# A change to a kernel

A Trainium2 kernel in Tile for eight cores. Each change is traced through the code before it is run; then its result is given, and at the end why.

## The inputs

From the reference program:

~~~python
D_MODEL = 1024
BATCH = 1
SEQ = 1024
DEPTH = 1
CHUNK = 128
SG_HEADS = 8
SG_WIDTH = D_MODEL
SG_HEAD_DIM = SG_WIDTH // SG_HEADS
CV_WIDTH = D_MODEL
CV_K = 31
FFN_DIM = 2816
FFN_K = 3
EPS = 1e-6
IN_COLS = 2 * SG_WIDTH + 2 * CV_WIDTH + 2 * D_MODEL
kernel_name = "hybrid_gmlp_conformer_convffn_encoder"
_drawn_inputs = setup_float32
def setup_float32(seed: int = 0) -> dict:
    key = jax.random.key(0)
    ks = jax.random.split(key, 20)
    f32 = jnp.float32
    L, D = DEPTH, D_MODEL
    def nrm(k, shape, scale):
        return jax.random.normal(k, shape, f32) * scale
    return {
        "x": jax.random.normal(ks[0], (BATCH, SEQ, D), f32),
        "norm1_g": 1.0 + nrm(ks[1], (L, D), 0.02),
        "w_in": nrm(ks[2], (L, D, IN_COLS), D ** -0.5),
        "sg_ln_g": 1.0 + nrm(ks[3], (L, SG_WIDTH), 0.02),
        "sg_ln_b": nrm(ks[4], (L, SG_WIDTH), 0.02),
        "sg_w": nrm(ks[5], (L, SG_HEADS, CHUNK, CHUNK), CHUNK ** -0.5),
        "sg_b": 1.0 + nrm(ks[6], (L, SG_HEADS, CHUNK), 0.1),
        "w_a_out": nrm(ks[7], (L, SG_WIDTH, D), SG_WIDTH ** -0.5),
        "cv_dw_w": nrm(ks[8], (L, CV_K, CV_WIDTH), CV_K ** -0.5),
        "cv_dw_b": nrm(ks[9], (L, CV_WIDTH), 0.02),
        "cv_ln_g": 1.0 + nrm(ks[10], (L, CV_WIDTH), 0.02),
        "cv_ln_b": nrm(ks[11], (L, CV_WIDTH), 0.02),
        "w_b_out": nrm(ks[12], (L, CV_WIDTH, D), CV_WIDTH ** -0.5),
        "w_o": nrm(ks[13], (L, D, D), D ** -0.5),
        "norm2_g": 1.0 + nrm(ks[14], (L, D), 0.02),
        "w_up": nrm(ks[15], (L, D, 2 * FFN_DIM), D ** -0.5),
        "ffn_dw_w": nrm(ks[16], (L, FFN_K, FFN_DIM), FFN_K ** -0.5),
        "ffn_dw_b": nrm(ks[17], (L, FFN_DIM), 0.02),
        "w_down": nrm(ks[18], (L, FFN_DIM, D), FFN_DIM ** -0.5),
        "final_g": 1.0 + nrm(ks[19], (D,), 0.02),
    }
def setup_float32(seed=0):
    import zlib
    import numpy as np
    out = dict(_drawn_inputs(seed))
    spreads = {}
    factors = {'norm1_g': 3.482,
     'sg_ln_g': 8.0,
     'sg_ln_b': 8.0,
     'cv_dw_b': 18.937,
     'cv_ln_g': 62.352,
     'cv_ln_b': 64.0,
     'norm2_g': 12.288,
     'ffn_dw_b': 16.894,
     'final_g': 8.047,
     'sg_b': 3.819}
    for name, (base, spread) in spreads.items():
        noise = np.random.default_rng([zlib.crc32(name.encode()), seed]).standard_normal(out[name].shape)
        drawn = base * np.exp(spread * noise) if base else spread * noise
        out[name] = __import__('jax').numpy.asarray(drawn.astype(out[name].dtype))
    for name, factor in factors.items():
        out[name] = (out[name] * factor).astype(out[name].dtype)
    return out
def setup_inputs():
    return {k: jnp.asarray(v).astype(jnp.bfloat16) for k, v in setup_float32(0).items()}
~~~

## The kernel

This version passes the check below.

~~~python
from contextlib import ExitStack
import concourse.bass as bass
import concourse.tile as tile
from concourse import mybir
from concourse.masks import make_identity
from concourse.replica_groups import get_cc_xor_peer_info
BF = mybir.dt.bfloat16
F32 = mybir.dt.float32
ACT = mybir.ActivationFunctionType
OP = mybir.AluOpType
ALL = ("core_a", "core_b", "hbm")
GROUPS = [list(range(8))]
P = 128
EPS = 1e-6
MB = [128, 128, 96]
def input_shard_spec():
    return {
        "cv_dw_w": (None, None, ALL),
        "cv_dw_b": (None, ALL),
        "ffn_dw_w": (None, None, ALL),
        "ffn_dw_b": (None, ALL),
        "x": (None, ALL, None),
        "w_down": (None, None, ("core_a", "core_b")),
        "final_g": (("core_a", "core_b"),),
    }
def kernel(tc: tile.TileContext, ins: dict, outs: list) -> None:
    nc = tc.nc
    out = outs[0]
    V, A, G, PE, SP = nc.vector, nc.scalar, nc.gpsimd, nc.tensor, nc.sync
    pid = SP.partition_id()
    with ExitStack() as ctx:
        sb = ctx.enter_context(tc.sbuf_pool(name="sb", bufs=1))
        ov = ctx.enter_context(tc.sbuf_pool(name="ov", bufs=1))
        rot = ctx.enter_context(tc.sbuf_pool(name="rot", bufs=2))
        ps = ctx.enter_context(tc.psum_pool(name="ps", bufs=6))
        pst = ctx.enter_context(tc.psum_pool(name="pst", bufs=2))
        ET = mybir.EngineType
        ctx.enter_context(tc.manual_schedule(engines={ET.PE, ET.Activation, ET.DVE, ET.SP, ET.Pool}))
        def after(dma, ins):
            tc.add_manual_dep(
                dma.ins,
                ins.ins.name,
                mybir.DependencyInfo(mybir.DependencyClass.Sync, mybir.DependencyReason.DATA),
                reason="pace",
            )
        def T(shape, dt, name):
            return sb.tile(list(shape), dt, name=name)
        def O(shape, dt, name, kb):
            return ov.tile(list(shape), dt, name=name, offset=int(kb * 1024))
        def MM(shape=(P, 512)):
            return ps.tile(list(shape), F32, tag="mm", name="mm")
        def TP():
            return pst.tile([P, 4, P], BF, tag="tp", name="tp")
        nrecv = T([P, 8, 1024], BF, "nrecv")
        uvrecv = T([P, 8, 256], BF, "uvrecv")
        grecv = T([P, 8, 256], BF, "grecv")
        crecv = T([P, 8, P], BF, "crecv")
        srecv = T([P, 8, 2], F32, "srecv")
        Rb = T([P, 8, P], F32, "Rb")
        arecv = {(b, t): T([P, 8, P], BF, f"arecv{b}{t}") for b in range(3) for t in range(4)}
        res = T([P, 4, 257], F32, "res")
        fin = T([P, 2, 8, 260], BF, "fin")
        wa, wb, wo = (T([P, 8, 1024], BF, n) for n in ("wa", "wb", "wo"))
        land = [fin[:, 0], fin[:, 1], wa[:, :, 0:260], wb[:, :, 0:260]]
        recvs = [t[:] for t in (nrecv, uvrecv, grecv, crecv, srecv, Rb, res, fin, *arecv.values())] + land[2:]
        w_in = ins["w_in"]
        xo = T([P, 1024], BF, "xo")
        for i in range(2):
            SP.dma_start(out=xo[:, i * 512 : (i + 1) * 512], in_=ins["x"][0, :, i * 512 : (i + 1) * 512])
        g1r = T([8, P], BF, "g1r")
        SP.dma_start(out=g1r[:], in_=ins["norm1_g"][0].rearrange("(k p) -> k p", p=P))
        win_ag = O([P, 8, 2, P], BF, "win_ag", 0)
        win_uv = O([P, 8, 256], BF, "win_uv", 4)
        win_gg = O([P, 8, 256], BF, "win_gg", 8)
        def wslice(c0, n, k0, k1):
            return w_in[0, k0 * P : k1 * P, bass.ds(pid * n + c0, n)].rearrange("(k p) c -> p k c", p=P)
        def load_ag(k0, gi):
            c0 = (2048, 3072)[gi]
            return SP.dma_start(out=win_ag[:, k0 : k0 + 4, gi, :], in_=wslice(c0, 128, k0, k0 + 4))
        load_ag(0, 1)
        load_ag(0, 0)
        load_ag(4, 1)
        taps = T([32, P], BF, "taps")
        G.memset(taps[:], 0.0)
        SP.dma_start(out=taps[0:31, :], in_=ins["cv_dw_w"][0])
        cvb = T([P, 1], BF, "cvb")
        SP.dma_start(out=cvb[:], in_=ins["cv_dw_b"].rearrange("o c -> c o"))
        warm = T([P, 512], BF, "warm")
        V.memset(warm[:], 0.0)
        wact = T([P, 1], F32, "wact")
        V.memset(wact[:], 0.0)
        A.activation(wact[:], wact[:], ACT.Sqrt)
        ident = T([P, P], BF, "ident")
        make_identity(nc, ident[:])
        mhalf = T([P, 1], F32, "mhalf")
        G.memset(mhalf[:], -0.5)
        epst = T([P, 1], F32, "epst")
        G.memset(epst[:], EPS)
        ones = T([P, P], BF, "ones")
        G.memset(ones[:], 1.0)
        identf = T([P, P], F32, "identf")
        V.tensor_copy(identf[:], ident[:])
        onesf = T([P, P], F32, "onesf")
        G.memset(onesf[:], 1.0)
        hT = O([P, 1056], BF, "hT", 26.5)
        G.memset(hT[:, 0:15], 0.0)
        G.memset(hT[:, 1039:1056], 0.0)
        def warmup(n):
            pm = MM()
            for _ in range(n):
                PE.matmul(pm[:], warm[:, 0:P], warm[:], start=True, stop=True)
        PIECES = [(0, 1), (1, 2), (2, 4), (4, 5), (5, 6), (6, 7), (7, 8)]
        nsems = len(PIECES) + 5 + 1 + 3 + 5 + 1 + 4
        with tc.collective(replica_groups=GROUPS, shared_outs=recvs, sems=nsems) as cc:
            sems = list(cc.sems)
            def send(dst, src, **kw):
                s = sems.pop()
                n = cc.remote_dma_broadcast_einops(dst, src, remote_sem=s, **kw)
                cc.wait_inc(s, n, acquire=[dst])
            def a2a(dst, src):
                send(dst, src, rearrange="R p S f -> S p R f")
            def ag(dst, src):
                send(dst, src, repeat="R p f -> S p R f")
            def rstd(ssq, n):
                t = rot.tile([P, 1], F32, name="rs_t")
                if n == 2:
                    G.tensor_scalar(t[:], ssq[:, 0:1], ssq[:, 1:2], EPS, OP.add, OP.add)
                else:
                    G.tensor_scalar(t[:], ssq[:, 0:1], EPS, None, OP.add)
                r = rot.tile([P, 1], F32, name="rs_r")
                G.tensor_tensor(r[:], t[:], mhalf[:], OP.pow)
                return r
            def sumsq(src, dst):
                junk = rot.tile([P, 512], BF, name="junk")
                j = junk[:] if len(src.shape) == 2 else junk[:].rearrange("p (q c) -> p q c", q=src.shape[1])
                A.activation(j, src, ACT.Square, scale=1.0 / 32, accum_out=dst)
            nsend = T([P, 8, P], BF, "nsend")
            nfl = nsend[:].rearrange("p a b -> p (a b)")
            def transposes(src, h):
                tp = TP()
                for k in range(4):
                    PE.transpose(tp[:, k, :], src[:, (h * 4 + k) * P : (h * 4 + k + 1) * P], ident[:])
                return tp
            def send_T(src, g, k0, k1):
                tp = TP()
                for k in range(k0, k1):
                    PE.transpose(tp[:, k - k0, :], src[:, k * P : (k + 1) * P], ident[:])
                return send_piece(tp, g, k0, k1)
            def send_piece(tp, g, k0, k1):
                e = V.tensor_tensor(
                    nsend[:, k0:k1, :],
                    tp[:, 0 : k1 - k0, :],
                    g[:, k0:k1].unsqueeze(2).to_broadcast([P, k1 - k0, P]),
                    OP.mult,
                )
                sl = slice(k0 * P, k1 * P)
                ag(nrecv[:, :, sl], nfl[:, sl])
                return e
            def send_row(r, dst):
                dg = rot.tile([P, P], F32, name="dg", bufs=1)
                V.tensor_scalar(dg[:], identf[:], r[:], None, OP.mult)
                pr = pst.tile([P, P], F32, tag="tp", name="pr")
                PE.matmul(pr[:], onesf[:], dg[:], start=True, stop=True)
                rs = rot.tile([P, P], F32, name="rs_row", bufs=1)
                e = V.tensor_copy(rs[:], pr[:])
                ag(dst[:], rs[:])
                return e
            nr = nrecv[:].rearrange("p r (k t) -> p r k t", k=8)
            warmup(6)
            pg = pst.tile([P, 8], BF, tag="tp", name="pg")
            PE.transpose(pg[:], g1r[:], ident[0:8, 0:8])
            warmup(2)
            ss1 = T([P, 4], F32, "ss1")
            for i in range(2):
                c = i * 512
                junk = rot.tile([P, 512], BF, name="junk")
                A.activation(
                    junk[:, 0:256], xo[:, c : c + 256], ACT.Square, scale=1.0 / 32, accum_out=ss1[:, 2 * i : 2 * i + 1]
                )
                junkv = rot.tile([P, 512], BF, name="junk")
                xv = xo[:, c + 256 : c + 512]
                V.scalar_tensor_tensor(
                    junkv[:, 0:256], xv, 1.0 / 1024, xv, OP.mult, OP.mult, accum_out=ss1[:, 2 * i + 1 : 2 * i + 2]
                )
            r1 = T([P, 1], F32, "r1")
            V.tensor_reduce(r1[:], ss1[:], mybir.AxisListType.X, OP.add)
            A.activation(r1[:], r1[:], ACT.Sqrt, bias=epst[:])
            V.reciprocal(r1[:], r1[:])
            dr = T([P, P], BF, "dr")
            V.tensor_scalar(dr[:], ident[:], r1[:], None, OP.mult)
            g1 = T([P, 8], F32, "g1")
            V.tensor_copy(g1[:], pg[:])
            A.activation(wact[:], mhalf[:], ACT.Gelu_apprx_tanh)
            for k0, k1 in PIECES:
                tp = pst.tile([P, 4, P], F32, tag="tp", name="tpx")
                for k in range(k0, k1):
                    PE.matmul(tp[:, k - k0, :], xo[:, k * P : (k + 1) * P], dr[:], start=True, stop=True)
                e = send_piece(tp, g1, k0, k1)
                if k0 == 1:
                    after(load_ag(4, 0), e)
            wsc = MM((P, 4, 8))
            for b in range(4):
                for j in range(4):
                    PE.matmul(
                        wsc[32 * j : 32 * j + 32, b, :],
                        taps[:, 32 * b : 32 * b + 32],
                        ident[0:32, 8 * j : 8 * j + 8],
                        start=True,
                        stop=True,
                        tile_position=(0, 32 * j),
                    )
            e4 = T([P, 32], BF, "e4")
            for j in range(4):
                G.tensor_copy(e4[32 * j : 32 * j + 32, :], ident[32 * j : 32 * j + 32, 32 * j : 32 * j + 32])
            cw = T([P, 32, 32], BF, "cw")
            V.scalar_tensor_tensor(
                cw[:],
                e4[:].unsqueeze(1).to_broadcast([P, 32, 32]),
                0.5,
                wsc[:].rearrange("p b i -> p (b i)").unsqueeze(2).to_broadcast([P, 32, 32]),
                OP.mult,
                OP.mult,
            )
            V.memset(fin[:], 0.0)
            warmup(1)
            agmm = []
            acc = {(gi, t): MM() for t in range(2) for gi in (1, 0)}
            for k in range(8):
                for (gi, t), pm in acc.items():
                    m = PE.matmul(
                        pm[:].rearrange("p (r t) -> p r t", r=4),
                        win_ag[:, k, gi, :],
                        nr[:, t * 4 : (t + 1) * 4, k, :],
                        start=(k == 0),
                        stop=(k == 7),
                    )
                    agmm.append(m)
            for k0 in (0, 4):
                d = SP.dma_start(out=win_uv[:, k0 : k0 + 4, :], in_=wslice(0, 256, k0, k0 + 4))
                if k0 == 0:
                    after(d, agmm[4])
            for k0 in (0, 4):
                d = SP.dma_start(out=win_gg[:, k0 : k0 + 4, :], in_=wslice(4096, 256, k0, k0 + 4))
            sgw = O([P, 8, P], BF, "sgw", 20.5)
            SP.dma_start(out=sgw[:], in_=ins["sg_w"][0].rearrange("h i j -> i h j"))
            sgb = T([P, 8], BF, "sgb")
            SP.dma_start(out=sgb[:], in_=ins["sg_b"][0].rearrange("h i -> i h"))
            gB, bB = O([P, 1024], BF, "gB", 22.5), O([P, 1024], BF, "bB", 24.5)
            SP.dma_start(out=gB[:], in_=ins["sg_ln_g"].broadcast_to([P, 1024]))
            SP.dma_start(out=bB[:], in_=ins["sg_ln_b"].broadcast_to([P, 1024]))
            cg, cb, g2 = (T([P, 8], BF, n) for n in ("cg", "cb", "g2"))
            for t, n in ((cg, "cv_ln_g"), (cb, "cv_ln_b"), (g2, "norm2_g")):
                SP.dma_start(out=t[:], in_=ins[n][0].rearrange("(k p) -> p k", p=P))
            def load_rows(w, name):
                v = ins[name][0].rearrange("(r p) c -> p r c", p=P)
                first = None
                for r in range(8):
                    for i in range(2):
                        sl = slice(i * 512, (i + 1) * 512)
                        d = SP.dma_start(out=w[:, r, sl], in_=v[:, r, sl])
                        first = first or d
                return first
            X = O([P, 4, 1032], BF, "X", 12)
            for t in range(2):
                tg = rot.tile([P, 512], BF, name="tg")
                A.activation(tg[:], acc[1, t][:], ACT.Tanh, scale=0.5)
                V.scalar_tensor_tensor(
                    hT[:, 15 + t * 512 : 15 + (t + 1) * 512], tg[:], 1.0, acc[0, t][:], OP.add, OP.mult
                )
            for j in range(4):
                for b in range(4):
                    (SP if b % 2 else G).dma_start(
                        out=X[32 * j : 32 * j + 32, b, 0:1031],
                        in_=hT[32 * b : 32 * b + 32, 8 * j : 8 * j + 1031],
                    )
            load_rows(wa, "w_a_out")
            load_rows(wb, "w_b_out")
            load_rows(wo, "w_o")
            wup = T([P, 8, 704], BF, "wup")
            for k0 in range(0, 8, 2):
                for i in range(2):
                    SP.dma_start(
                        out=wup[:, k0 : k0 + 2, i * 352 : (i + 1) * 352],
                        in_=ins["w_up"][0, k0 * P : (k0 + 2) * P, bass.ds(pid * 352 + i * 2816, 352)].rearrange(
                            "(k p) c -> p k c", p=P
                        ),
                    )
            fw, fb = T([P, 3, 3], BF, "fw"), T([P, 3], BF, "fb")
            G.memset(fw[:, 2, :], 0.0)
            G.memset(fb[:, 2:3], 0.0)
            for b in range(3):
                m = MB[b]
                SP.dma_start(out=fw[:m, b, :], in_=ins["ffn_dw_w"][0, :, b * P : b * P + m].rearrange("k c -> c k"))
                SP.dma_start(out=fb[:m, b : b + 1], in_=ins["ffn_dw_b"][:, b * P : b * P + m].rearrange("o c -> c o"))
            fg = T([P, 256], BF, "fg")
            SP.dma_start(out=fg[:], in_=ins["final_g"][:].unsqueeze(0).broadcast_to([P, 256]))
            wd = [T([P, 8, 256], BF, "wd0"), T([P, 8, 256], BF, "wd1"), None]
            wdv = ins["w_down"][0].rearrange("(r f) c -> f r c", r=8)
            def load_wd(b):
                ds = []
                for r in range(0, 8, 2):
                    ds.append(SP.dma_start(out=wd[b][: MB[b], r : r + 2, :], in_=wdv[b * P : b * P + MB[b], r : r + 2, :]))
                if b == 2:
                    for r in range(6):
                        c = 2 * P + 32 * (r % 3)
                        SP.dma_start(out=wd[2][96:128, r, :], in_=wdv[c : c + 32, 6 + r // 3, :])
                return ds[0]
            g2f = T([P, 8], F32, "g2f")
            V.tensor_copy(g2f[:], g2[:])
            fwf, fbf = T([P, 3, 3], F32, "fwf"), T([P, 3], F32, "fbf")
            sgbf = T([P, 8], F32, "sgbf")
            V.tensor_copy(sgbf[:], sgb[:])
            cgh, cbh = T([P, 8], F32, "cgh"), T([P, 8], F32, "cbh")
            V.tensor_scalar(cgh[:], cg[:], 0.5, None, OP.mult)
            V.tensor_scalar(cbh[:], cb[:], 0.5, None, OP.mult)
            def natural(w, c):
                pm = MM((P, 256))
                for k in range(8):
                    PE.matmul(pm[:], nr[:, c, k, :], w[:, k, :], start=(k == 0), stop=(k == 7))
                return pm
            uvsend = O([P, 8, 256], BF, "uvsend", 30.75)
            for c in range(8):
                A.activation(uvsend[:, c, :], natural(win_uv, c)[:], ACT.Gelu_apprx_tanh)
            a2a(uvrecv[:], uvsend[:])
            wsT = O([P, 8, P], BF, "wsT", 28.75)
            for h in range(2):
                tp = TP()
                for k in range(4):
                    PE.transpose(tp[:, k, :], sgw[:, h * 4 + k, :], ident[:])
                V.tensor_copy(wsT[:, h * 4 : h * 4 + 4, :], tp[:])
            csend, csq = T([P, 8, P], BF, "csend"), T([P, 8, P], BF, "csq")
            for t in range(2):
                pc = MM()
                for i in range(8):
                    for b in range(4):
                        PE.matmul(
                            pc[32 * b : 32 * b + 32, :],
                            cw[:, b * 8 + i, :],
                            X[:, b, i + t * 512 : i + t * 512 + 512],
                            start=(i == 0),
                            stop=(i == 7),
                            tile_position=(0, 32 * b),
                        )
                sl = slice(t * 4, t * 4 + 4)
                pv = pc[:].rearrange("p (s t) -> p s t", s=4)
                A.activation(csend[:, sl, :], pv, ACT.Identity, bias=cvb[:, 0:1])
                V.tensor_tensor(csq[:, sl, :], csend[:, sl, :], csend[:, sl, :], OP.mult)
            csem = sems.pop()
            to_all = "R p S f -> S p R f"
            cn_inc = cc.remote_dma_broadcast_einops(crecv[:], csend[:], remote_sem=csem, rearrange=to_all)
            gsend = O([P, 8, 256], BF, "gsend", 0)
            def gate(c):
                A.activation(gsend[:, c, :], natural(win_gg, c)[:], ACT.Tanh, scale=0.5)
            gate(0)
            pstat = MM((P, 8, 2))
            for s in range(8):
                PE.matmul(pstat[:, s, 0:1], csend[:, s, :], ones[:, 0:1], start=True, stop=True)
                PE.matmul(pstat[:, s, 1:2], csq[:, s, :], ones[:, 0:1], start=True, stop=True)
            ssend = T([P, 8, 2], F32, "ssend")
            V.tensor_copy(ssend[:], pstat[:])
            cn_inc += cc.remote_dma_broadcast_einops(srecv[:], ssend[:], remote_sem=csem, rearrange=to_all)
            cc.wait_inc(csem, cn_inc, acquire=[crecv[:], srecv[:]])
            gate(1)
            gate(2)
            gate(3)
            st, mv = T([P, 2, 6], F32, "st"), T([P, 2], F32, "mv")
            vr = uvrecv[:].rearrange("p a b -> p (a b)")
            for i in range(2):
                V.bn_stats(st[:, i, :], vr[:, 1024 + i * 512 : 1536 + i * 512])
            V.bn_aggr(mv[:], st[:])
            rv = rstd(mv[:, 1:2], 1)
            vn = O([P, 1024], BF, "vn", 4)
            V.tensor_scalar(vn[:], vr[:, 1024:2048], mv[:, 0:1], rv[:], OP.subtract, OP.mult)
            V.tensor_tensor(vn[:], vn[:], gB[:], OP.mult)
            V.tensor_tensor(vn[:], vn[:], bB[:], OP.add)
            gate(4)
            gate(5)
            sgu = O([P, 1024], BF, "sgu", 6)
            pmx = []
            for i in range(2):
                pm = MM()
                for j in range(4):
                    h = i * 4 + j
                    PE.matmul(
                        pm[:, j * P : (j + 1) * P], wsT[:, h, :], vn[:, h * P : (h + 1) * P], start=True, stop=True
                    )
                pmx.append(pm)
            tot, sm = T([P, 2], F32, "tot"), T([P, 4], F32, "sm")
            V.tensor_reduce(tot[:], srecv[:].rearrange("p r f -> p f r"), mybir.AxisListType.X, OP.add)
            V.tensor_scalar(sm[:, 0:2], tot[:], 1.0 / 1024, None, OP.mult)
            V.tensor_tensor(sm[:, 2:3], sm[:, 0:1], sm[:, 0:1], OP.mult)
            V.tensor_tensor(sm[:, 3:4], sm[:, 1:2], sm[:, 2:3], OP.subtract)
            V.tensor_scalar(sm[:, 3:4], sm[:, 3:4], 0.0, None, OP.max)
            rc = rstd(sm[:, 3:4], 1)
            for h in range(8):
                if h == 3:
                    dgs = T([P, 2, P], BF, "dgs")
                    V.tensor_scalar(dgs[:, 0, :], ident[:], rc[:], None, OP.mult)
                    V.tensor_scalar(dgs[:, 1, :], dgs[:, 0, :], sm[:, 0:1], None, OP.mult)
                sl = slice(h * P, (h + 1) * P)
                V.scalar_tensor_tensor(
                    sgu[:, sl], pmx[h // 4][:, (h % 4) * P : (h % 4 + 1) * P], sgbf[:, h : h + 1], vr[:, sl], OP.add, OP.mult
                )
            gate(6)
            gate(7)
            a2a(grecv[:], gsend[:])
            def evac(tp, dst, h, eng=V):
                if eng is A:
                    A.copy(dst[:, h * 4 : h * 4 + 4, :], tp[:])
                else:
                    V.tensor_copy(dst[:, h * 4 : h * 4 + 4, :], tp[:])
            sguT = O([P, 8, P], BF, "sguT", 14)
            evac(transposes(sgu, 0), sguT, 0, A)
            pb = MM((P, 2, P))
            PE.matmul(pb[:], ones[:], dgs[:], start=True, stop=True)
            rb = T([P, 2, P], BF, "rb")
            V.tensor_copy(rb[:], pb[:])
            evac(transposes(sgu, 1), sguT, 1, A)
            wd[2] = O([P, 8, 256], BF, "wd2", 0)
            def gated(pm, r, first, dst):
                V.scalar_tensor_tensor(dst, grecv[:, first + r, :], 1.0, pm, OP.add, OP.mult)
            pya = [MM(), MM()]
            for i, h in ((0, 0), (1, 0), (0, 1), (1, 1)):
                for r in range(h * 4, h * 4 + 4):
                    PE.matmul(
                        pya[i][:], sguT[:, r, :], wa[:, r, i * 512 : (i + 1) * 512], start=(r == 0), stop=(r == 7)
                    )
            cn, ct, cy = (O([P, 8, P], BF, n, kb) for n, kb in (("cn", 26.5), ("ct", 28.75), ("cy", 30.75)))
            sT = csq
            m1 = O([P, 1024], F32, "m1", 20.5)
            mg = vn
            mT = sguT
            for q in range(2):
                sl = slice(q * 4, q * 4 + 4)
                V.tensor_tensor(cn[:, sl, :], crecv[:, sl, :], rb[:, 0:1, :].to_broadcast([P, 4, P]), OP.mult)
                V.tensor_tensor(cn[:, sl, :], cn[:, sl, :], rb[:, 1:2, :].to_broadcast([P, 4, P]), OP.subtract)
                for r in range(q * 4, q * 4 + 4):
                    A.activation(ct[:, r, :], cn[:, r, :], ACT.Tanh, bias=cbh[:, r : r + 1], scale=cgh[:, r : r + 1])
                    G.tensor_scalar(cy[:, r, :], cn[:, r, :], cgh[:, r : r + 1], cbh[:, r : r + 1], OP.mult, OP.add)
            for q in range(2):
                for r in range(q * 4, q * 4 + 4, 2):
                    V.scalar_tensor_tensor(
                        sT[:, r : r + 2, :], ct[:, r : r + 2, :], 1.0, cy[:, r : r + 2, :], OP.add, OP.mult
                    )
                for r in (2 * q, 2 * q + 1):
                    gated(pya[q][:, (r % 2) * 256 : (r % 2 + 1) * 256], r, 0, m1[:, r * 256 : (r + 1) * 256])
            w2 = wup[:].rearrange("p k (two c) -> p k two c", two=2)
            w2a = O([P, 8, P], BF, "w2a", 32.75)
            G.tensor_copy(w2a[:, :, 0:96], w2[:, :, 0, 256:352])
            G.tensor_copy(w2a[:, :, 96:128], w2[:, :, 1, 320:352])
            pyb = [MM(), MM((P, 256)), MM((P, 256))]
            pho = [MM(), MM()]
            def wb_half():
                for r in range(8):
                    PE.matmul(pyb[0][:], sT[:, r, :], wb[:, r, 0:512], start=(r == 0), stop=(r == 7))
            def wb_quarter(q, r0, r1):
                for r in range(r0, r1):
                    PE.matmul(
                        pyb[q - 1][:],
                        sT[:, r, :],
                        wb[:, r, q * 256 : (q + 1) * 256],
                        start=(r == 0),
                        stop=(r == 7),
                    )
            def wo_mm(i, r0, r1):
                for r in range(r0, r1):
                    PE.matmul(
                        pho[i][:], mT[:, r, :], wo[:, r, i * 512 : (i + 1) * 512], start=(r == 0), stop=(r == 7)
                    )
            def merge(q):
                sl = slice(q * 256, (q + 1) * 256)
                m2 = rot.tile([P, 512], F32, name="f4", bufs=4)
                gated(pyb[0][:, q * 256 : (q + 1) * 256] if q < 2 else pyb[q - 1][:], q, 4, m2[:, 0:256])
                V.tensor_tensor(mg[:, sl], m2[:, 0:256], m1[:, sl], OP.add)
            def turn(q):
                tp = TP()
                for k in range(2):
                    PE.transpose(tp[:, k, :], mg[:, (q * 2 + k) * P : (q * 2 + k + 1) * P], ident[:])
                A.copy(mT[:, q * 2 : q * 2 + 2, :], tp[:, 0:2, :])
            wb_half()
            merge(0)
            merge(1)
            wb_quarter(2, 0, 8)
            turn(0)
            merge(2)
            wb_quarter(3, 0, 4)
            turn(1)
            wb_quarter(3, 4, 8)
            merge(3)
            wo_mm(0, 0, 2)
            turn(2)
            wo_mm(0, 2, 4)
            turn(3)
            wo_mm(0, 4, 8)
            hx = O([P, 4, 257], F32, "hx", 26.5)
            hb = sgu
            ss2 = T([P, 2], F32, "ss2")
            halves = [slice(i * 512, (i + 1) * 512) for i in range(2)]
            def hq(q):
                sl = slice(q * 256, (q + 1) * 256)
                V.scalar_tensor_tensor(
                    hb[:, sl], pho[q // 2][:, (q % 2) * 256 : (q % 2 + 1) * 256], 0.5, xo[:, sl], OP.mult, OP.add
                )
            def hfull(i):
                d = hx[:, 2 * i : 2 * i + 2, 0:256]
                V.scalar_tensor_tensor(
                    d,
                    pho[i][:].rearrange("p (q c) -> p q c", q=2),
                    0.5,
                    xo[:, halves[i]].rearrange("p (q c) -> p q c", q=2),
                    OP.mult,
                    OP.add,
                )
            hq(0)
            hq(1)
            sumsq(hb[:, 0:512], ss2[:, 0:1])
            wo_mm(1, 0, 2)
            send_T(hb, g2f, 0, 1)
            send_T(hb, g2f, 1, 2)
            wo_mm(1, 2, 4)
            send_T(hb, g2f, 2, 4)
            wo_mm(1, 4, 8)
            hq(2)
            hq(3)
            sumsq(hb[:, 512:1024], ss2[:, 1:2])
            send_T(hb, g2f, 4, 6)
            def up(accs, c0, ks):
                for k in ks:
                    for (b, t), pm in accs.items():
                        m = MB[b]
                        PE.matmul(
                            pm[:m].rearrange("p (r t) -> p r t", r=4),
                            wup[:, k, c0 + b * P : c0 + b * P + m],
                            nr[:, t * 4 : (t + 1) * 4, k, :],
                            start=(k == 0),
                            stop=(k == 7),
                        )
            g01 = {(b, t): MM() for b in range(2) for t in range(2)}
            up(g01, 0, range(0, 1))
            send_T(hb, g2f, 6, 8)
            hfull(1)
            hfull(0)
            r2 = rstd(ss2, 2)
            r2k = T([P, 1], F32, "r2k")
            G.tensor_copy(r2k[:], r2[:])
            G.tensor_copy(hx[:, :, 256:257], r2[:].unsqueeze(1).to_broadcast([P, 4, 1]))
            V.tensor_copy(fwf[:], fw[:])
            V.tensor_copy(fbf[:], fb[:])
            gT = [O([P, 1026], BF, f"gT{b}", 34.75 + 2.25 * b) for b in range(3)]
            for b in range(3):
                G.memset(gT[b][:, 0:1], 0.0)
                G.memset(gT[b][:, 1025:1026], 0.0)
            def gate_out(accs):
                for (b, t), pm in accs.items():
                    m = MB[b]
                    sl = slice(t * 512, (t + 1) * 512)
                    V.tensor_tensor(gT[b][:m, 1 + t * 512 : 1 + (t + 1) * 512], pm[:m], Rf[:m, sl], OP.mult)
            up(g01, 0, range(1, 4))
            row = send_row(r2k, Rb)
            after(load_wd(0), row)
            load_wd(1)
            load_wd(2)
            rsem = sems.pop()
            for arm in tc.SwitchCoreId([ET.Pool]):
                rank = arm.logical % 8
                ph, f = divmod(rank, 2)
                n = 0
                for x in (2, 4, 6):
                    mate = get_cc_xor_peer_info(arm.logical, x, node_id_4=arm.node_id_4)
                    cc.remote_dma(
                        res[:, ph, :],
                        hx[:, (rank ^ x) // 2, :],
                        remote_sem=rsem,
                        pid=mate.peer_pid,
                        routing_id=mate.peer_routing_id,
                        dma_engine_mask=mate.peer_dma_mask,
                    )
                    n += bin(mate.peer_dma_mask).count("1")
                G.tensor_copy(res[:, ph, :], hx[:, ph, :])
                cc.wait_inc(rsem, n, acquire=[res[:, p, :] for p in range(4) if p != ph])
            up(g01, 0, range(4, 8))
            Rf = Rb[:].rearrange("p r t -> p (r t)")
            gate_out(g01)
            asends = {
                (b, t): O([P, 8, P], BF, f"asend{b}{t}", 8 + 2 * (b * 2 + t % 2)) for b in range(3) for t in range(4)
            }
            ge = {(b, t): O([P, 512], BF, f"ge{b}{t}", 20.5 + b * 2 + t) for b in range(3) for t in range(2)}
            acs, pvs = {}, {}
            def tap1(b, t):
                m = MB[b]
                ac = acs[b, t] = rot.tile([P, 512], F32, name="f4", bufs=4)
                A.activation(
                    ac[:m],
                    gT[b][:m, 1 + t * 512 : 513 + t * 512],
                    ACT.Identity,
                    bias=fbf[:m, b : b + 1],
                    scale=fwf[:m, b, 1:2],
                )
            def tap(b, t, i):
                m = MB[b]
                o = t * 512 + i
                ac = acs[b, t]
                V.scalar_tensor_tensor(ac[:m], gT[b][:m, o : 512 + o], fwf[:m, b, i : i + 1], ac[:m], OP.mult, OP.add)
            def tap0(b, t):
                tap(b, t, 0)
            def tap2(b, t):
                tap(b, t, 2)
            def gelu(b, t):
                A.activation(ge[b, t][: MB[b]], acs[b, t][: MB[b]], ACT.Gelu_apprx_tanh)
            def times_val(b, t, rows, pv):
                sl = slice(t % 2 * 256, t % 2 * 256 + 256)
                V.tensor_tensor(
                    asends[b, t][rows, 0:2, :],
                    ge[b, t // 2][rows, sl].rearrange("p (s t) -> p s t", s=2),
                    pv[:, sl].rearrange("p (s t) -> p s t", s=2),
                    OP.mult,
                )
            def spread(b, t):
                m = MB[b]
                src = asends[b, t][:m, 0:2, :].rearrange("p s t -> p (s t)").unsqueeze(1).to_broadcast([m, 3, 256])
                dst = asends[b, t][:m, 2:8, :].rearrange("p (q s) t -> p q (s t)", q=3)
                if t == 3 and b != 1:
                    A.copy(dst, src)
                else:
                    (V if t == 0 else G).tensor_copy(dst, src)
            def phase(t, order, done=()):
                sem, n, ends = sems.pop(), 0, []
                for b in order:
                    if b not in done:
                        third(t) if b == 2 else whole(b, t)
                    dst, src = pair(b, t)
                    n += cc.remote_dma_broadcast_einops(dst, src, remote_sem=sem, rearrange=to_all)
                    ends.append(dst)
                cc.wait_inc(sem, n, acquire=ends)
            def fold(t, copy):
                a = arecv[2, t]
                for r in range(6):
                    c = 32 * (r % 3)
                    copy(a[96:128, r, :], a[c : c + 32, 6 + r // 3, :])
            def pair(b, t):
                return arecv[b, t][: MB[b]], asends[b, t][: MB[b]]
            def values(b, t):
                pvs[b, t] = MM() if (b, t) != (1, 1) else pst.tile([P, 512], F32, tag="tp", name="pv")
                up({(b, t): pvs[b, t]}, 352, range(8))
            pA = [MM(), MM()]
            for t in range(2):
                for k in range(8):
                    PE.matmul(
                        pA[t][:].rearrange("p (r t) -> p r t", r=4),
                        w2a[:, k, :],
                        nr[:, t * 4 : (t + 1) * 4, k, :],
                        start=(k == 0),
                        stop=(k == 7),
                    )
            pB = MM()
            for k in range(8):
                for t in range(2):
                    PE.matmul(
                        pB[64 * t : 64 * t + 64].rearrange("p (r t) -> p r t", r=4),
                        w2[:, k, 1, 256:320],
                        nr[:, t * 4 : (t + 1) * 4, k, :],
                        start=(k == 0),
                        stop=(k == 7),
                        tile_position=(0, 64 * t),
                    )
            values(0, 0)
            values(1, 0)
            values(0, 1)
            values(1, 1)
            def gate2(t):
                sl = slice(t * 512, (t + 1) * 512)
                V.tensor_tensor(gT[2][0:96, 1 + t * 512 : 1 + (t + 1) * 512], pA[t][0:96], Rf[0:96, sl], OP.mult)
            def third(t):
                times_val(2, t, slice(0, 64), pB[64 * (t // 2) : 64 * (t // 2) + 64])
                times_val(2, t, slice(64, 96), pA[t // 2][96:128])
                spread(2, t)
            def whole(b, t):
                times_val(b, t, slice(0, P), pvs[b, t // 2][:])
                spread(b, t)
            tap1(0, 0)
            tap1(1, 0)
            tap0(0, 0)
            tap0(1, 0)
            tap2(0, 0)
            tap2(1, 0)
            gate2(0)
            gelu(0, 0)
            tap1(2, 0)
            gelu(1, 0)
            gate2(1)
            tap0(2, 0)
            tap2(2, 0)
            tap1(0, 1)
            gelu(2, 0)
            tap1(1, 1)
            tap0(0, 1)
            third(0)
            phase(0, (2, 0), done=(2,))
            tap1(2, 1)
            tap2(0, 1)
            gelu(0, 1)
            whole(1, 0)
            a2a(*pair(1, 0))
            fold(0, A.copy)
            phase(1, (2, 0, 1))
            tap0(1, 1)
            tap0(2, 1)
            tap2(1, 1)
            gelu(1, 1)
            tap2(2, 1)
            gelu(2, 1)
            fold(1, A.copy)
            phase(2, (0, 1, 2))
            phase(3, (0, 1, 2))
            cols = [[(0, 256)]] * 3 + [[(0, 128), (128, 256)]]
            def ssv(t):
                n = len(cols[t])
                return land[t][:, :, 256 : 256 + 2 * n].bitcast(F32)
            def down(t, i, between=None):
                c0, c1 = cols[t][i]
                n = c1 - c0
                py = MM((P, 256)) if t else pst.tile([P, 256], F32, tag="tp", name="py")
                for b in range(3):
                    slots = 6 if b == 2 else 8
                    for r in range(slots):
                        PE.matmul(
                            py[:, 0:n],
                            arecv[b, t][:, r, :],
                            wd[b][:, r, c0:c1],
                            start=(b == 0 and r == 0),
                            stop=(b == 2 and r == slots - 1),
                        )
                y = rot.tile([P, 256], F32, name="y")
                V.scalar_tensor_tensor(y[:, 0:n], py[:, 0:n], res[:, t, 256:257], res[:, t, c0:c1], OP.mult, OP.add)
                later = between() if between else None
                junk = rot.tile([P, 512], BF, name="junk")
                A.activation(junk[:, 0:n], y[:, 0:n], ACT.Square, scale=1.0 / 32, accum_out=ssv(t)[:, 0, i : i + 1])
                V.tensor_tensor(land[t][:, 0, c0:c1], y[:, 0:n], fg[:, c0:c1], OP.mult)
                return later
            def peers_of(arm):
                rank = arm.logical % 8
                return rank, [
                    get_cc_xor_peer_info(arm.logical - rank + r, r, node_id_4=arm.node_id_4) for r in range(1, 8)
                ]
            def give(arm, t, i, sem):
                rank, peers = peers_of(arm)
                c0, c1 = cols[t][i]
                if c1 == 256:
                    c1 += 2 * len(cols[t])
                if rank:
                    me = peers[rank - 1]
                    cc.remote_dma(
                        land[t][:, rank, c0:c1].bitcast(F32),
                        land[t][:, 0, c0:c1].bitcast(F32),
                        remote_sem=sem,
                        pid=me.peer_pid,
                        routing_id=me.peer_routing_id,
                        dma_engine_mask=me.peer_dma_mask,
                    )
            def take(arm, t):
                rank, peers = peers_of(arm)
                w = 256 + 2 * len(cols[t])
                if not rank:
                    n = sum(bin(p.peer_dma_mask).count("1") for p in peers)
                    cc.wait_inc(fsem[t], len(cols[t]) * n, acquire=[land[t][:, 1:8, 0:w]])
                elif t > 1:
                    G.memset(land[t][:, 1:8, 256:w], 0.0)
            def rows_of(t, f):
                return land[t][:, :, 0:256].rearrange("p (q f) d -> p f q d", f=2)[:, f]
            def sums(ts):
                s1 = rot.tile([P, 4], F32, name="s1", bufs=3)
                for j, t in enumerate(ts):
                    v = ssv(t).rearrange("p (q f) a -> p f q a", f=2)
                    d = s1[:, 2 * j : 2 * j + 2]
                    if len(cols[t]) == 1:
                        V.tensor_reduce(d, v[:, :, :, 0], mybir.AxisListType.X, OP.add)
                    else:
                        V.tensor_reduce(d, v, mybir.AxisListType.XY, OP.add)
                s1 = s1[:, 0 : 2 * len(ts)]
                A.activation(s1, s1, ACT.Sqrt, bias=epst[:])
                return s1
            def inverse(s1):
                r3 = rot.tile([P, 2], F32, name="r3", bufs=4)
                V.reciprocal(r3[:], s1)
                return r3
            def normalize(t, f, r, eng=V):
                if eng is A:
                    A.activation(rows_of(t, f), rows_of(t, f), ACT.Copy, scale=r)
                else:
                    eng.tensor_scalar(rows_of(t, f), rows_of(t, f), r, None, OP.mult)
            def store(*blocks):
                with tc.If(pid == 0):
                    for t, f in blocks:
                        r0 = (2 * t + f) * P
                        SP.dma_start(out=out[0, r0 : r0 + P, :].rearrange("p (q d) -> p q d", q=4), in_=rows_of(t, f))
            fsem = [sems.pop() for _ in range(4)]
            def exchange(gives, takes=()):
                for arm in tc.SwitchCoreId([ET.Pool]):
                    for t, i in gives:
                        give(arm, t, i, fsem[t])
                    for t in takes:
                        take(arm, t)
            down(0, 0)
            wsq = T([P, 1], F32, "wsq")
            A.activation(wsq[:], mhalf[:], ACT.Sqrt, scale=-1.0)
            down(1, 0)
            exchange([(0, 0), (1, 0)], takes=(0, 1))
            fold(2, V.tensor_copy)
            fold(3, V.tensor_copy)
            def first(t, root):
                def work():
                    r = inverse(root)
                    normalize(t, 0, r[:, 0:1])
                    return r
                return work
            ra = down(2, 0, first(0, sums((0,))))
            root = sums((1,))
            normalize(0, 1, ra[:, 1:2])
            store((0, 0), (0, 1))
            exchange([(2, 0)], takes=(2, 3))
            rb1 = down(3, 0, first(1, root))
            root2 = down(3, 1, lambda: sums((2,)))
            exchange([(3, 0), (3, 1)])
            normalize(1, 1, rb1[:, 1:2])
            store((1, 0), (1, 1))
            rc2 = inverse(root2)
            normalize(2, 0, rc2[:, 0:1])
            root3 = sums((3,))
            normalize(2, 1, rc2[:, 1:2])
            store((2, 0), (2, 1))
            rd = inverse(root3)
            normalize(3, 0, rd[:, 0:1])
            normalize(3, 1, rd[:, 1:2])
            store((3, 0), (3, 1))
~~~

## The check

Each version is built for the chip and then run in the instruction-level simulator with its race detector on. The run must end, and the outputs must be finite and agree with the reference within bounds. A version can fail by a data race, a semaphore race, a deadlock, NaN or inf, wrong values, a read of memory that it has not written, or a refusal by the build. The simulator fills memory that was never written with NaN and refuses most reads of bytes that still belong to an earlier tile. Tile gives a tile its slot at its first write; tiles of one tag take their slots in the order in which the code first writes them, while other ready work may be reordered; a deadlock over slots is found when the kernel is built.

## Change 1, to the kernel above

~~~diff
--- before.py
+++ after.py
@@ -596,15 +596,11 @@
                     bias=fbf[:m, b : b + 1],
                     scale=fwf[:m, b, 1:2],
                 )
-            def tap(b, t, i):
+            def tap(b, t, i, eng=V):
                 m = MB[b]
                 o = t * 512 + i
                 ac = acs[b, t]
-                V.scalar_tensor_tensor(ac[:m], gT[b][:m, o : 512 + o], fwf[:m, b, i : i + 1], ac[:m], OP.mult, OP.add)
-            def tap0(b, t):
-                tap(b, t, 0)
-            def tap2(b, t):
-                tap(b, t, 2)
+                eng.scalar_tensor_tensor(ac[:m], gT[b][:m, o : 512 + o], fwf[:m, b, i : i + 1], ac[:m], OP.mult, OP.add)
             def gelu(b, t):
                 A.activation(ge[b, t][: MB[b]], acs[b, t][: MB[b]], ACT.Gelu_apprx_tanh)
             def times_val(b, t, rows, pv):
@@ -623,11 +619,10 @@
                     A.copy(dst, src)
                 else:
                     (V if t == 0 else G).tensor_copy(dst, src)
-            def phase(t, order, done=()):
+            def phase(t, order):
                 sem, n, ends = sems.pop(), 0, []
                 for b in order:
-                    if b not in done:
-                        third(t) if b == 2 else whole(b, t)
+                    third(t) if b == 2 else whole(b, t)
                     dst, src = pair(b, t)
                     n += cc.remote_dma_broadcast_einops(dst, src, remote_sem=sem, rearrange=to_all)
                     ends.append(dst)
@@ -677,38 +672,34 @@
             def whole(b, t):
                 times_val(b, t, slice(0, P), pvs[b, t // 2][:])
                 spread(b, t)
-            tap1(0, 0)
-            tap1(1, 0)
-            tap0(0, 0)
-            tap0(1, 0)
-            tap2(0, 0)
-            tap2(1, 0)
+            for t in range(2):
+                for b in range(2):
+                    tap1(b, t)
+            for i in (0, 2):
+                for b in range(2):
+                    tap(b, 0, i)
+            for b in range(2):
+                for i in (0, 2):
+                    tap(b, 1, i, G)
             gate2(0)
             gelu(0, 0)
+            gelu(1, 0)
             tap1(2, 0)
-            gelu(1, 0)
             gate2(1)
-            tap0(2, 0)
-            tap2(2, 0)
-            tap1(0, 1)
+            tap(2, 0, 0)
+            tap(2, 0, 2)
             gelu(2, 0)
-            tap1(1, 1)
-            tap0(0, 1)
-            third(0)
-            phase(0, (2, 0), done=(2,))
             tap1(2, 1)
-            tap2(0, 1)
+            phase(0, (2, 0))
+            tap(2, 1, 0)
             gelu(0, 1)
             whole(1, 0)
             a2a(*pair(1, 0))
+            tap(2, 1, 2)
+            gelu(1, 1)
+            gelu(2, 1)
             fold(0, A.copy)
             phase(1, (2, 0, 1))
-            tap0(1, 1)
-            tap0(2, 1)
-            tap2(1, 1)
-            gelu(1, 1)
-            tap2(2, 1)
-            gelu(2, 1)
             fold(1, A.copy)
             phase(2, (0, 1, 2))
             phase(3, (0, 1, 2))
~~~

### Trace

1. The diff by hunk.
 - `tap` gains `eng=V`, and the instruction becomes `eng.scalar_tensor_tensor`. `tap0` and `tap2` go. Buffers: `acs` (pool `rot`, tag `f4`, 4 slots), `gT`, `fwf`.
 - `phase` loses `done`, so it always calls `third` or `whole` before its send. Buffers: `asends`, `ge`, `arecv`, one semaphore per call.
 - The call sequence is rewritten. Four `tap1` calls come first, then taps (0,0) and (1,0) on V and taps (0,1) and (1,1) on G. `gelu(1,0)` moves ahead of `tap1(2,0)`. `third(0)` now runs inside `phase(0, (2, 0))`. `tap1(2,1)` comes before that phase, and `gelu(1,1)` and `gelu(2,1)` come before `fold(0)`.

2. Names. `tap0`, `tap2` and `done=` must have no caller left. The printed sequence uses only `tap(b, t, i)` and `tap(b, t, i, G)`. The later calls are `phase(1, (2, 0, 1))`, `phase(2, (0, 1, 2))` and `phase(3, (0, 1, 2))`, none with `done`. No stale name remains.

3. Coverage of the taps. Both taps are needed for all six pairs (b, t).
 - `for i in (0, 2): for b in range(2): tap(b, 0, i)` gives (0,0) and (1,0), on V.
 - `for b in range(2): for i in (0, 2): tap(b, 1, i, G)` gives (0,1) and (1,1), on G.
 - `tap(2, 0, 0)`, `tap(2, 0, 2)`, `tap(2, 1, 0)` and `tap(2, 1, 2)` give the rest on V.
 Each pair gets exactly taps 0 and 2 after its `tap1` and before its `gelu`. For (2,1) the line `tap(2, 1, 2)` stands ahead of `gelu(2, 1)`. The values of the convolution are complete, and the order of additions is unchanged: centre, left, right.

4. Slots of `f4`. The earlier users are the four `m2` tiles of `merge`, whose last reads are `V.tensor_tensor(mg[:, sl], m2..., m1...)`. Those precede everything here on V.
 - First trips: `tap1(0,0)`, `tap1(1,0)`, `tap1(0,1)` and `tap1(1,1)`, since the loop runs t outside and b inside, take slots 0 to 3.
 - Fifth tile: `tap1(2, 0)` needs slot 0, held by (0,0). Its last reader is `gelu(0, 0)`, which is ahead of `tap1(2, 0)` on A.
 - Sixth tile: `tap1(2, 1)` needs slot 1, held by (1,0), and `gelu(1, 0)` stands two lines ahead of `tap1(2, 0)`.
 Could an A instruction wait for a release that stands behind it on A? No: both releasing `gelu` calls come before. `gelu(0,0)` waits for V taps that need only `tap1(0,0)` and, through V's queue, `tap1(1,0)`, both ahead of it on A. No cycle closes through the slots.

5. Contents of `gT` at the moved reads. `gate_out(g01)` writes columns 1..1024 for b = 0, 1 and both t, before any tap in the code. G wrote columns 0 and 1025.
 - `tap1(0, 1)` reads 513..1024.
 - Tap (b,1,0) reads 512..1023.
 - Tap (b,1,2) reads 514..1025, whose last column is the memset one.
 - For b = 2, `gate2(0)` precedes `tap1(2, 0)`. `gate2(1)` precedes `tap(2, 0, 2)`, which reads 2..513 and so one column of the second half. It also precedes `tap1(2, 1)`.
 All bytes are written first, in 96 rows for b = 2, which match `[:m]`.

6. Operands of the new G instruction. `ac` is `F32` in `rot`, an SBUF pool. `gT[b]` is bf16 in `ov`. `fwf[:m, b, i:i+1]` is a `[128, 1]` F32 scalar in `sb`. None is in PSUM, which the Trainium skill bars from GpSimd. The form uses mult and add with two tensors and one pointer scalar. G already runs `G.tensor_scalar` with pointer scalars and `G.tensor_tensor`, but no printed line runs `scalar_tensor_tensor` on G. The Trainium skill does not say whether Pool has this instruction. Nothing printed refuses it, so this stays a residual risk. Its elementwise work is plausible for the engine, whose skill page calls it slower for two inputs, not wrong.

7. Ordering of two G taps in sequence on one `ac`. The GPSIMD page warns that consecutive Pool instructions do not hold the eight cores together when one reads partitions that another core wrote. Tap 2 reads at each partition what tap 0 wrote at the same partition, and each core serves its own 16 partitions in both. The shared zero columns of `gT` were also written partition by partition. Across engines, `ac` goes from A (`tap1`) to G to A (`gelu`), and `fwf` from V to G. These are ordinary tile accesses, for which Tile places the semaphores. No unordered pair appears.

8. Engine queues, in the manual order.
 - A: four `tap1`, `gelu(0,0)`, `gelu(1,0)`, `tap1(2,0)`, `gelu(2,0)`, `tap1(2,1)`, `gelu(0,1)`, `gelu(1,1)`, `gelu(2,1)`, `fold(0)`, then phase 1 (its spreads go to G), `fold(1)`.
 - V: four taps, `gate2(0)`, `gate2(1)`, taps (2,0), `third(0)`, `whole(0,0)`, `tap(2,1,0)`, `whole(1,0)`, `tap(2,1,2)`, then phase 1.
 - G: the residual exchange with its wait, four taps, sends of phase 0, later spreads and sends.
 Does G wait on A while A waits on G? G's taps wait only for `tap1(0,1)` and `tap1(1,1)`, the third and fourth of this A group. A first needs G at `gelu(0, 1)`, after all of them. A needs V at `tap1(2,0)` for `gate2(0)`, which waits on `pA` and `Rf` only. V needs A at `tap(2,1,0)` for `tap1(2,1)`, which needs `gate2(1)`, earlier on V. All edges point backward.

9. Across cores. `fold(0, A.copy)` waits for `arecv[2, 0]`, filled by the peers' phase 0. A peer sends it after its four G taps and `third(0)`, and the second send under the same count after `whole(0,0)` too, none of which needs a fold or a remote piece of phase 0. The residual wait ahead of the G taps needs only `hx` from peers, sent before their own taps. With `gelu(1,1)` and `gelu(2,1)` now ahead of the fold, A does more before it blocks, and those depend on local G and V work that stands ahead. No cross-core cycle.

10. Semaphores. `phase(0, (2, 0))` pops one as before, `a2a(*pair(1, 0))` pops the next, then phases 1 to 3. `third` pops none. The pop order and the count `nsems` stay. The send order of phase 0 is still b = 2, then b = 0, and its wait still sums both with `ends` of two regions. Nothing new can meet a wait.

11. Overlaid bytes. `ge` for (0,1), (1,1), (2,1) lies at 21.5, 23.5 and 25.5 KiB, each 1 KiB, ending at 26.5 where `hx` begins. The latest earlier owners are `m1` (20.5 to 24.5) and `bB` (24.5 to 26.5), both last read by V well before. Writing `ge` earlier than `phase(1, ...)` touches no `asends` bytes, which end at 20 KiB. `third(1)` reads `ge[2, 0]` since `t // 2` is 0, and `phase(2)` first reads `ge[.., 1]`.

12. PSUM. `values`, `pA` and `pB` keep their places, and no tap touches PSUM. Their V readers, from `gate2(0)`, `gate2(1)` and `third(0)` through the calls of phases 1 to 3, keep their relative order, so releases for `down` are unaffected.

13. Weighing. No slot, order, coverage or semaphore fault was found. The riskiest new access is G's in-place update of `ac` for (0,1) and (1,1). It is closed by the semaphores that Tile places for these ordinary tile accesses and by `gelu(0, 1)` and `gelu(1, 1)` standing after it as tracked readers. The remaining doubt is whether the build takes `scalar_tensor_tensor` on Pool. The forecast is a pass, with a build refusal as the main alternative.

Verdict before the run: it passes the check (chance of passing: 77 in 100).

### Result

The version was refused by the build.

~~~text
ValueError: I-3680: Engine Pool is invalid for TensorScalarPtr instruction. Must be DVE. A scalar_tensor_tensor runs only on the Vector engine (DVE), and the compiler refuses the program. Use nc.vector.scalar_tensor_tensor
~~~

## Trying a fix

Step 6 left this open and step 13 named it as the remaining doubt: I-3680 refuses `tap(b, 1, i, G)`, whose `scalar_tensor_tensor` becomes a TensorScalarPtr instruction on Pool and must be DVE. A repair can keep these taps on G, using `tensor_scalar` and `tensor_tensor`, with an SBUF product tile.

~~~diff
--- before.py
+++ after.py
@@ -597,9 +597,15 @@
                     scale=fwf[:m, b, 1:2],
                 )
+            prod = O([P, 512], F32, "prod", 30.75)
             def tap(b, t, i, eng=V):
                 m = MB[b]
                 o = t * 512 + i
                 ac = acs[b, t]
-                eng.scalar_tensor_tensor(ac[:m], gT[b][:m, o : 512 + o], fwf[:m, b, i : i + 1], ac[:m], OP.mult, OP.add)
+                src, w = gT[b][:m, o : 512 + o], fwf[:m, b, i : i + 1]
+                if eng is G:
+                    G.tensor_scalar(prod[:m], src, w, None, OP.mult)
+                    G.tensor_tensor(ac[:m], ac[:m], prod[:m], OP.add)
+                else:
+                    V.scalar_tensor_tensor(ac[:m], src, w, ac[:m], OP.mult, OP.add)
             def gelu(b, t):
                 A.activation(ge[b, t][: MB[b]], acs[b, t][: MB[b]], ACT.Gelu_apprx_tanh)
~~~

G now runs only instruction kinds that it already runs, and the product stays F32. `prod` fills 30.75 to 32.75 KiB, after `hx` ends near 30.52 and before `w2a`; the earlier owners `uvsend` and `cy` are finished, so no space is added. Both Pool instructions use the same partitions, hence the same cores. The main risk is a second fault hidden behind the refusal, such as a queue cycle, but the order shows none. Chance of passing: 87 in 100.

The patched version passed the check.

The pass confirms that Pool takes the two-instruction form and that `prod` at 30.75 KiB disturbs no live bytes. It cures the fault and keeps the (0,1) and (1,1) taps on G; it gives up only the fused form there, two Pool instructions per tap with one shared product tile. No second fault showed behind the refusal, and no other printed line puts the fused form on G. The patched version was not run on a chip.

## Why change 1 failed

The deciding rule comes from the message: `scalar_tensor_tensor`, a tensor with a scalar and then a second tensor in one instruction, runs only on the Vector engine. Shapes, dtypes and values play no part, and one such call is enough. Before the change `tap` named V in its instruction, so no caller could send it elsewhere; the new `eng` argument removed that protection.

On a chip. The build refuses this version, so no program exists and nothing reaches a chip.

The trace in hindsight. Step 6 went wrong in how it weighed its own finding. It noted that "no printed line runs `scalar_tensor_tensor` on G", then called the elementwise work "plausible for the engine". That G runs the two separate forms, or that Pool is slower at elementwise work, is no evidence that it takes the fused one. Every `scalar_tensor_tensor` in the passing kernel is on V, while the compute that its own lines call on G is `tensor_scalar`, `tensor_tensor`, `tensor_copy` and `memset`. That pattern was a warning, though no proof. Step 13 named the build refusal as the main alternative, yet ranked it below a pass.

Step 8 misstates one thing: it lists "the residual exchange with its wait" on G. By default `cc.wait_inc` executes nothing and holds no engine; later accesses to the buffers in `acquire=` wait for the count. So the "residual wait ahead of the G taps" in step 9 is no wait on that queue either. Neither slip changes those steps' conclusions. Step 4 miscounts: `gelu(1, 0)` stands one line ahead of `tap1(2, 0)`, not two; the order it relies on holds.

The build stopped before the slot, overlay and queue findings could be tested on the failing version. The patched version keeps its call order and passed, which agrees with them.

To carry over. When a change moves an instruction to another engine through an engine parameter, check that this exact fused form is allowed there; `scalar_tensor_tensor` is for the Vector engine only, even though Pool takes `tensor_scalar` and `tensor_tensor`.
